# A change to a kernel

A Trainium2 kernel in raw Bass. Each change is traced through the code before it is run; then its result is given, and at the end why.

## The inputs

From the reference program:

~~~python
D_MODEL = 1024
BATCH = 1
SEQ = 512
DEPTH = 2
HEAD_DIM = 64
D_MIX = D_MODEL
DN_HEADS = 6
DN_WIDTH = DN_HEADS * HEAD_DIM
FX_HEADS = 6
FX_WIDTH = FX_HEADS * HEAD_DIM
POOL_GROUPS = 4
POOL_WIDTH = D_MIX - DN_WIDTH - FX_WIDTH
POOL_GROUP_DIM = POOL_WIDTH // POOL_GROUPS
POOL_WINDOWS = (2, 4, 8, 16)
CONV_WIDTH = 4
DN_CHUNK = 64
FX_BLOCK = 128
D_FF = 2816
N_EXPERTS = 8
TOP_K = 2
D_FF_EXPERT = 1536
N_DENSE = (DEPTH + 1) // 2
N_MOE = DEPTH // 2
EPS = 1e-6
N_IN = 4 * DN_WIDTH + 2 * DN_HEADS + 3 * FX_WIDTH + FX_HEADS + POOL_WIDTH
F32 = jnp.float32
DEPTH_2 = 1
CHUNK = 64
N_MEM = 256
A_HEADS = 8
A_HEAD_DIM = 64
A_WIDTH = A_HEADS * A_HEAD_DIM
DECAY_LORA = 64
AAA_LORA = 64
GATE_LORA = 128
LNX_EPS = 64e-5
B_BLOCKS = 8
B_WIDTH = 512
B_BLOCK_DIM = B_WIDTH // B_BLOCKS
B_CONV = 4
LRU_C = 8.0
X_HEADS = 4
X_HEAD_DIM = D_MODEL // X_HEADS
FFN_CONV = 3
NORM_EPS = 1e-6
RWKV_COLS = 3 * A_WIDTH + DECAY_LORA + AAA_LORA + GATE_LORA
_drawn_inputs = setup_inputs
def setup_inputs(seed=0):
    out = dict(first_inputs(seed))
    for name, value in second_inputs(seed + 1).items():
        if name != "x":
            out[name + "_2"] = value
    return out
def setup_inputs(seed=0):
    import zlib
    import numpy as np
    out = dict(_drawn_inputs(seed))
    spreads = {}
    factors = {'fx_qnorm': 3.849,
     'fx_knorm': 3.444,
     'b_in_2': 2.725,
     'k_k_2': 8.0,
     'k_a_2': 3.254,
     'lnx_g_2': 4.09,
     'lnx_b_2': 8.0,
     'conv_b_b_2': 3.892,
     'b_rg_a_2': 8.0,
     'b_rg_x_2': 8.0,
     'norm_x_g_2': 8.0,
     'norm_mem_g_2': 7.849,
     'ffn_conv_b_2': 33.618,
     'norm_ffn_g_2': 8.0}
    for name, (base, spread) in spreads.items():
        noise = np.random.default_rng([zlib.crc32(name.encode()), seed]).standard_normal(out[name].shape)
        drawn = base * np.exp(spread * noise) if base else spread * noise
        out[name] = __import__('jax').numpy.asarray(drawn.astype(out[name].dtype))
    for name, factor in factors.items():
        out[name] = (out[name] * factor).astype(out[name].dtype)
    return out
~~~

## The kernel

This version passes the check below. Parts that the changes do not touch are left out, as marked.

~~~python
import math
from contextlib import ExitStack
import concourse.bass as bass
from concourse import mybir
F32 = mybir.dt.float32
F32R = mybir.dt.float32r
ALU = mybir.AluOpType
ACT = mybir.ActivationFunctionType
AX = mybir.AxisListType
P = 128
T = 512
D = 1024
DT = D // P
TT = T // P
HD = 64
CH = 64
NCH = T // CH
EPS = 1e-6
BANK = 512
SLOT = 3 * DT * P
EARLY, EARLY_AT = DT // 2 * 3 * P, 223_200
class Machine:
# ... lines 23 to 26 left out
        self.all_banks = None
        self.free_sems, self.cleared_sems = [], []
    def name(self, what):
        self.phases += 1
        return f"{what}_{self.phases}"
# ... lines 32 to 37 stand in the diff
        self.m, self.nc, self.what, self.sems, self.tensors = m, m.nc, m.name(what), [], 0
    def sb(self, name, shape, dt=F32):
        self.tensors += 1
        return self.enter_context(self.nc.sbuf_tensor(f"{self.what}_{self.tensors}_{name}", shape, dt))
    def banks(self):
        return self.m.all_banks
    def sem(self, name):
        s = self.m.free_sems.pop() if self.m.free_sems else self.nc.alloc_semaphore(f"{name}_{self.what}_{len(self.sems)}")
# ... lines 46 to 64 left out
    rows, i = [], m.ins
# ... lines 66 to 90 left out
def setup_phase(m, persist):
# ... lines 92 to 96 left out
    m.ident = persist.sb("ident", [P, P])
    m.ones = persist.sb("ones", [P, P])
# ... lines 99 to 108 left out
    with Phase(m, "setup") as ph:
        stage = ph.sb("stage", [P, stages, P])
        xs, rows = ph.sb("xs", [P, TT, D]), ph.sb("rows", [P, 3 * P])
        ps = ph.banks()
# ... lines 113 to 128 left out
        def _(pool):
            pool.memset(stage[:, :, :], 0.0).then_inc(zeroed, 1)
            pool.memset(m.ident[:, :], 0.0).then_inc(const, 1)
            pool.memset(m.ones[:, :], 1.0).then_inc(const, 1)
# ... lines 133 to 138 left out
            pool.affine_select(out=m.ident[:, :], in_=m.ident[:, :], compare_op=ALU.not_equal, fill=1.0, base=0,
# ... lines 140 to 142 left out
        def _(sp):
# ... lines 144 to 148 left out
            m.early.load(sp, gate_sources(m, 0, slice(0, HALF)))
        jobs = [(m.xT[:, k, :], k, T) for k in range(DT)] + [(m.params[:, s * P:(s + 1) * P], s, P) for s in range(stages)]
        @block.tensor
        def _(pe):
            pe.wait_ge(const, 7)
            for t in range(TT):
                pe.wait_ge(x_landed[t], 16)
                for k in range(DT):
                    last = pe.transpose(ps[:, k, t * P:(t + 1) * P], xs[:, t, k * P:(k + 1) * P], m.ident[:, :])
# ... lines 158 to 160 left out
            for s in range(stages):
                pe.wait_ge(copied_odd if s % 2 else copied_even, s // 2 + 1)
                pe.transpose(ps[:, s, 0:P], stage[:, s, :], m.ident[:, :]).then_inc(turned, 1)
# ... lines 164 to 181 left out
class Deferred:
    def __init__(self, m, ph, ps, x, gain, hi, lo, n=T, full=None, rstd=None, keep=None):
# ... lines 184 to 229 left out
    def sum_up(self, pe):
        if not self.known:
            pe.wait_ge(self.added_all, 1)
            pe.matmul(self.sums, self.m.ones[:, :], self.sq[:, 0, :], start=True, stop=True).then_inc(self.summed, 1)
# ... lines 234 to 251 left out
class Split:
    late = ()
    weights_ahead = False
    def __init__(self, ph, tiles, hi, lo):
        self.tiles, self.hi, self.lo = tiles, hi, lo
        self.rounded, self.done = ph.sem("y_rounded"), ph.sem("y_done")
# ... lines 258 to 261 left out
    def rounded_tile(self, pe, t):
        pe.wait_ge(self.rounded, t + 1)
    def roots(self, act, weights):
        for t, y in enumerate(self.tiles):
            if t in self.weights_before:
                weights(act, self.weights_before[t])
            act.activation(self.hi[:, t, :], y, ACT.Copy).then_inc(self.rounded, 1)
    def scale(self, dve, weights):
        for t, y in enumerate(self.tiles):
            if t in self.weights_before:
                weights(dve, self.weights_before[t])
            dve.wait_ge(self.rounded, t + 1)
# ... lines 274 to 288 left out
class LateSplit(Split):
    late = (0, 1, 2)
    order = (4, 5, 6, 7, 3)
    def __init__(self, ph, z, logs, hi, lo):
        self.z, self.logs, self.hi, self.lo = z, logs, hi, lo
        self.rooted, self.scaled, self.rounded, self.done = (ph.sem(f"z_{n}") for n in ("rooted", "scaled", "rounded", "done"))
# ... lines 295 to 301 left out
    def round_tiles(self, act):
        for t in self.late:
            act.wait_ge(self.scaled, t + 1)
            act.activation(self.hi[:, t, :], self.z[:, t, :], ACT.Copy).then_inc(self.rounded, 1)
    def rest_tiles(self, dve):
# ... lines 307 to 309 left out
        for t in self.late:
            dve.wait_ge(self.rounded, t + 1)
# ... lines 312 to 320 left out
class Early:
    def __init__(self, m, at):
        self.tile = m.nc.alloc_sbuf_tensor_at("early", [P, EARLY], F32, offset=at)
        self.landed, self.sent = m.nc.alloc_semaphore("early_landed"), 0
    def load(self, sp, sources):
        kt, width, at = sources[0].shape[1], sum(src.shape[2] for src in sources), 0
        for src in sources:
            sp.dma_start(self.view(kt, width)[:, :, at:at + src.shape[2]], src).then_inc(self.landed, 16)
            at += src.shape[2]
            self.sent += 16
# ... lines 331 to 333 left out
    def __init__(self, groups, nf, load, hi, lo, dve, act=None, kt=DT, n=T, loads=(1, 1), after=None, tiles_a_group=1):
        self.groups, self.nf, self.load, self.hi, self.lo = groups, nf, load, hi, lo
        self.dve, self.act, self.kt, self.n, self.loads = dve, act, kt, n, loads
        self.after, self.tiles_a_group = after, tiles_a_group
# ... lines 338 to 370 left out
def dense_phase(m, make_jobs, what="dense", first=None, then=None, slot_size=SLOT):
    nc = m.nc
    with Phase(m, what) as ph:
# ... lines 374 to 376 left out
        ps = ph.banks()
        landed = [[ph.sem(f"landed{s}{q}") for q in range(2)] for s in range(2)]
        first = first and first(ph, ps[:, 7:8])
        rounded, split, full, taken = (ph.sem(s) for s in ("rounded", "split", "full", "taken"))
# ... lines 381 to 424 left out
        def _(sp):
            for j, job in enumerate(jobs):
                def body(i, k, j=j, job=job):
                    slot, unit, _ = place(j, i, k)
                    sp.wait_ge(split, unit * 2 + 2)
                    sources = job.load(i * 2 + k)
                    assert len(sources) == sum(job.loads)
                    for q in range(2):
                        first = 0
                        if q == 0 and is_early(j, i, k):
                            sp.nop().then_inc(landed[slot][q], 16)
# ... lines 436 to 441 left out
            if then:
                sp.wait_ge(split, 5)
# ... lines 444 to 450 left out
        def walk(eng, split_group, empty, before, then, at_first, after_second, extra, opened=None):
# ... lines 452 to 500 left out
        def _(act):
            def round_unit(j, i, k, halves=(0, 1)):
                slot, unit, land = place(j, i, k)
                act.wait_ge(full, unit + 1)
                for q in halves:
# ... lines 506 to 508 left out
                    act.activation(jobs[j].view(w_hi[slot], q), raw_view(j, i, k, q), ACT.Copy).then_inc(rounded, 1)
# ... lines 510 to 518 left out
            def round_part(act, n):
                if n == 0:
                    act.wait_ge(m.early.landed, early_landed)
                act.activation(part_of(jobs[0].view(w_hi[0], 0), n), part_of(raw_view(0, 0, 0, 0), n), ACT.Copy
                               ).then_inc(rounded if n else part_rounded, 1)
# ... lines 524 to 558 left out
        def _(pe):
# ... lines 560 to 605 left out
            for j, job in enumerate(jobs):
                def body(i, k, j=j, job=job):
# ... lines 608 to 629 left out
                    for tiles, f in [(tiles, f) for tiles in passes for f in range(job.nf)]:
# ... lines 631 to 655 left out
                        for t in tiles:
# ... lines 657 to 663 left out
                            cols = slice(at * P, (at + 1) * P)
# ... lines 665 to 681 left out
def swiglu_jobs(m, ph, ps, buffers, norm, gate, up, down, ft, first):
    hid_hi, hid_lo, s, h = buffers
    scaled, silu_done, h_done, h_rounded = (ph.sem(n) for n in ("scaled", "silu_done", "h_done", "h_rounded"))
    def load(g):
        return [k_major(gate)[:, :, bass.ds(g * P, P)], k_major(up)[:, :, bass.ds(g * P, P)]]
# ... lines 687 to 714 left out
    half = 11
# ... lines 716 to 725 left out
    m.before = persist.sb("before", [P, CH])
# ... lines 727 to 743 left out
def make_masks(m, pool, done):
# ... lines 745 to 753 left out
    halves = (slice(0, CH), slice(CH, P))
    for mask, base in ((m.upto, 0), (m.before, -1)):
        step(pool.memset(mask[:, :], 1.0))
        for half in halves:
# ... lines 758 to 760 left out
    for half in halves:
# ... lines 762 to 768 left out
        for half in halves:
# ... lines 770 to 776 left out
def chunk_phase(m, r):
# ... lines 778 to 780 left out
    with Phase(m, "chunk") as ph:
# ... lines 782 to 784 left out
        ps = ph.banks()
# ... lines 786 to 793 left out
        rows = lambda k: slice(k * HD, (k + 1) * HD)
        chunk = lambda t, half: slice(t * P + half * CH, t * P + (half + 1) * CH)
        cols = lambda p, k: slice(p * P + k * HD, p * P + (k + 1) * HD)
# ... lines 797 to 971 left out
def scan_and_read_phase(m, r, then):
# ... lines 973 to 977 left out
    with Phase(m, "scan") as ph:
        ps = ph.banks()
        u_full, u_new, s_full, s_dec, s_new, crossed, inside = (
# ... lines 981 to 983 left out
        rows = lambda k: slice(k * HD, (k + 1) * HD)
# ... lines 985 to 1098 left out
def turn_part(m, ph, ps, pairs, n=T, banks=8):
# ... lines 1100 to 1103 left out
        for k, (src, _, tile) in enumerate(tiles):
# ... lines 1105 to 1110 left out
        for k, (_, dst, tile) in enumerate(tiles):
# ... lines 1112 to 1125 left out
def plain_job(m, w, first, groups, nf, dst, hi=None, lo=None, **more):
    def load(g):
        return two_loads(k_major(w), g * (nf * P) + first, nf)
# ... lines 1129 to 1134 left out
    return Job(groups, nf, load, hi if hi is not None else m.act_hi, lo if lo is not None else m.act_lo, dve, n=more.get("n", T))
def add_job(m, w, ps, nf=2):
    def load(g):
        return two_loads(k_major(w), g * (nf * P), nf)
# ... lines 1139 to 1149 left out
def woven_phase(m, what, make_groups, first, make_aside):
    nc = m.nc
    with Phase(m, what) as ph:
# ... lines 1153 to 1156 left out
        ps = ph.banks()
# ... lines 1158 to 1160 left out
        rounded, split, full, taken = (ph.sem(s) for s in ("rounded", "split", "full", "taken"))
# ... lines 1162 to 1166 left out
        halves = [(g, k) for g in range(len(groups)) for k in range(2)]
        N = len(halves)
        bank = lambda g: 4 * (g % 2)
        early_landed = m.early.sent
        landed_by, total = [], [0, 0, 0]
        for h, (g, _) in enumerate(halves):
# ... lines 1173 to 1315 left out
        ph.sem(n) for n in ("tap", "conv", "silu", "squared", "summed", "logged", "rooted", "normed"))
    (fsquared, fsummed, flogged, frooted, fnormed) = (
        ph.sem(n) for n in ("fsquared", "fsummed", "flogged", "frooted", "fnormed"))
    g_act, g_dve, rows_done, spread, made, turned, kept = (
        ph.sem(n) for n in ("g_act", "g_dve", "rows_done", "spread", "made", "turned", "kept"))
# ... lines 1321 to 1377 left out
    def keep(act, n, dst, p, bank=7):
# ... lines 1379 to 1518 left out
        for rows, total in ((slice(0, HD), into), (slice(HD, P), src)):
# ... lines 1520 to 1597 left out
    def turn(pe, src, p, bank=7):
# ... lines 1599 to 1674 left out
        ph.sem(s) for s in ("v_turned", "v_kept", "even_copied", "even_own", "odd_own", "odd_keys"))
    scored, causal, topped, exped, inverse, normed, turned, kept, out_full, out_kept = (
        ph.sem(s) for s in ("scored", "causal", "topped", "exped", "inverse", "normed", "turned", "kept", "out_full", "out_kept"))
# ... lines 1678 to 1809 left out
def dn_core_phase(m, layer, r, fx, ready, then):
    nc = m.nc
    pairs, L = 3, 6
    with Phase(m, "core") as ph:
# ... lines 1814 to 1817 left out
        ps = ph.banks()
# ... lines 1819 to 1827 left out
        weighed, squared, summed, logged, rounded, split = (
            ph.sem(s) for s in ("weighed", "squared", "summed", "logged", "rounded", "split"))
# ... lines 1830 to 1832 left out
        rows = lambda k: slice(k * HD, (k + 1) * HD)
        chunk = lambda t, half: slice(t * P + half * CH, t * P + (half + 1) * CH)
        cols = lambda p, k: slice(p * P + k * HD, p * P + (k + 1) * HD)
# ... lines 1836 to 2027 left out
        def _(act):
# ... lines 2029 to 2051 left out
            for t, tile in reversed(list(enumerate(ready))):
                if t == 2:
                    act.wait_ge(attention.out_kept, attention.PAIRS)
                act.activation(m.act_hi[:, pairs + t, :], tile, ACT.Copy).then_inc(rounded, 1)
# ... lines 2056 to 2064 left out
            for p in range(pairs):
                act.wait_ge(summed, p + 1)
                act.wait_ge(weighed, p + 1)
                act.activation(r.y_t[:, p, :], ps[:, 4 + p, :], ACT.Ln, scale=1.0 / HD, bias=m.eps[:, 0:1]).then_inc(logged, 1)
        @block.vector
        def _(dve):
# ... lines 2071 to 2137 left out
            for n, (t, tile) in enumerate(reversed(list(enumerate(ready)))):
                dve.wait_ge(rounded, n + 1)
                dve.tensor_tensor(m.act_lo[:, pairs + t, :], tile, m.act_hi[:, pairs + t, :].bitcast(F32), ALU.subtract).then_inc(split, 1)
# ... lines 2141 to 2145 left out
            for p in range(pairs - 1):
                dve.wait_ge(y_kept, p + 1)
                dve.scalar_tensor_tensor(out=r.z_t[:, p, :], in0=r.y_t[:, p, :], scalar=col(m, f"dn_onorm_{layer}"), in1=r.z_t[:, p, :],
                                         op0=ALU.mult, op1=ALU.mult).then_inc(weighed, 1)
# ... lines 2150 to 2155 left out
            last.then_inc(weighed, 1)
def gate_sources(m, l, rows=slice(0, DT)):
# ... lines 2158 to 2184 left out
            r.last = s.sb("last", [P, 3, NCH])
# ... lines 2186 to 2216 left out
QUAD = P // 4
SLOTS = P + QUAD
ITEMS = (2 * T + EXPERTS * (SLOTS - 1)) // SLOTS
ITEM_COLS = 16
PICKED = 2 * P
ROUTE_AT = 181_248
class Route:
    EARLY = 6
    GAIN = "norm2_1"
    def __init__(self, m):
# ... lines 2227 to 2229 left out
        self.squared, self.added, self.weighted = (m.nc.alloc_semaphore(f"route_{n}") for n in ("squared", "added", "weighted"))
# ... lines 2231 to 2256 left out
def route_phase(m, route, x_tok, x_rows, place, lists, table, slots, spare, piece):
# ... lines 2258 to 2260 left out
    with Phase(m, "route") as ph:
# ... lines 2262 to 2278 left out
        mine, shift, before = (ph.sb(n, [P, N]) for n in ("mine", "shift", "before"))
        RUN, PROB, NTH, ONE = (slice(32 * q, 32 * q + E) for q in range(4))
        DEEP = 3 * 32 + E
        ps = ph.banks()
# ... lines 2283 to 2346 left out
        def _(pe):
# ... lines 2348 to 2378 left out
            for b, src in ((0, chosen), (7, chosen), (1, prob)):
                for t in range(TT):
                    last = pe.transpose(ps[0:E, b, t * P:(t + 1) * P], src[:, t, :], m.ident[:, :])
# ... lines 2382 to 2389 left out
            turn_identity(m, pe, ps[:, 5, 0:P], TURNS[1])
# ... lines 2391 to 2397 left out
            pe.matmul(ps[0:1, 7, N:N + 1], m.ones[0:E, 0:1], tiles[0:E, :], start=True, stop=True).then_inc(made, 1)
        @block.vector
        def _(dve):
# ... lines 2401 to 2449 left out
            step(dve.tensor_tensor_scan(run[0:E, :], m.ones[0:E, 0:1].to_broadcast([E, T]), ps[0:E, 0, :], 0.0, ALU.mult, ALU.add))
# ... lines 2451 to 2455 left out
            step(dve.tensor_copy(lists[:, :, :, 0], own_i[:, :, :]))
            step(dve.tensor_copy(slots[:, 0:P], ints[:, :]))
            step(dve.tensor_copy(slots[:, P:PICKED].rearrange("p (c n) -> p c n", c=4), more_ints[:, :, :]))
# ... lines 2459 to 2471 left out
            step(dve.tensor_copy(lists[:, :, :, 1], result(1)))
            step(dve.scalar_tensor_tensor(out=lists[:, :, :, 2], in0=result(2), scalar=float(T), in1=lists[:, :, :, 0],
# ... lines 2474 to 2476 left out
def experts_phase(m, x_rows, y_rows, place, lists, table, slots, spare, piece, then):
    nc = m.nc
    PAIRS = 3
    A, B = 2 * PAIRS, 4
    U = A + B
# ... lines 2482 to 2485 left out
        for half in group:
# ... lines 2487 to 2491 left out
    SLOT_A, SLOT_B = DT * BANK, 6 * BANK
    halves = lambda v: SLOT_A // 2 if v % U < A else SLOT_B // 2
# ... lines 2494 to 2498 left out
    with Phase(m, "experts") as ph:
# ... lines 2500 to 2506 left out
        pick, slot_weight = ph.sb("pick", [P, TT, PICKED]), ph.sb("slot_weight", [P, 2])
        of_slot, row_of_slot = ph.sb("of_slot", [P, 2, 3]), ph.sb("row_of_slot", [P, 2], mybir.dt.uint32)
        way_back, way_of_slot = ph.sb("way_back", [P, 4]), ph.sb("way_of_slot", [P, 3], mybir.dt.uint32)
        xg_o, h_o, y_o = ph.sb("xg_o", [QUAD, D]), ph.sb("h_o", [P, P]), ph.sb("y_o", [P, 2, P])
        xo, ho = ph.sb("xo", [P, DT, QUAD]), ph.sb("ho", [P, 2 * A, QUAD])
        xg = ph.sb("xg", [P, D])
        xg_hi, xg_lo = ph.sb("xg_hi", [P, DT, P], F32R), ph.sb("xg_lo", [P, DT, P], F32R)
# ... lines 2514 to 2527 stand in the diff
        block = ph.enter_context(nc.Block())
        four = lambda bank: ps[:, bank, :].rearrange("p (a n) -> p a n", a=4)
        turned_o = lambda: ps[:, 5, 0:P].rearrange("p (c s) -> p c s", c=4)
        turned_x = lambda: ps[:, 3, 0:DT * QUAD].rearrange("p (k s) -> p k s", k=DT)
        lists_of = lambda: ps[:, 3, 0:6].rearrange("p (o c) -> p o c", o=2)
        pieces = y_rows.rearrange("r (c n) -> (r c) n", n=P)
        def items(eng):
# ... lines 2535 to 2543 stand in the diff
                        dst = raw[ring][:, :].rearrange("p (o k n) -> p o k n", o=1, k=DT // 2)
                        rows = slice(q * (DT // 2), (q + 1) * (DT // 2))
                        sp.dma_start(dst[:, :, :, :], (gate, up)[c % 2][:, bass.ds(e, 1), rows, c // 2 * BANK:(c // 2 + 1) * BANK]
                                     ).then_inc(landed[ring], 16)
                    else:
                        half, part = down_units[c - A]
                        dst = raw[ring][:, 0:SLOT_B // 2].rearrange("p (o k n) -> p o k n", o=1, k=3)
                        rows = slice(3 * q, 3 * q + 3)
                        sp.dma_start(dst[:, :, :, :],
# ... lines 2553 to 2563 stand in the diff
                    load(i, v, e)
                load(i, U, sp.value_load(table[0:1, 1:][:, bass.ds(i, 1)], min_val=0, max_val=EXPERTS - 1))
            def load_back(c):
                for t in range(TT):
                    first_row = (1 + c) * T + t * P
# ... lines 2569 to 2571 left out
            sp.wait_ge(raw_used, n * HALVES + 14)
            load_back(0)
            sp.wait_ge(all_sent, 1)
            load_back(1)
            m.early.load(sp, then)
        def landed_by(i, half):
            before = sum(ring_of(g) == ring_of(half) for g in range(half))
            return i * (16 * USES[ring_of(half)]) + 16 * (before + 1)
# ... lines 2580 to 2592 stand in the diff
                pool.wait_ge(y_kept_second, n + 2)
                pool.sem_inc(y_asked, 1)
                pool.indirect_dma_start(y_rows[:, :], bass.IndirectOffsetOnAxis(ap=way_of_slot[:, 0:1], axis=0), y[:, :], None
                                        ).then_inc(y_landed, 16)
                pool.wait_ge(yo_kept, n * 2 + 4)
                pool.sem_inc(y_asked, 1)
                for half in range(2):
                    pool.indirect_dma_start(pieces, bass.IndirectOffsetOnAxis(ap=way_of_slot[:, 1 + half:2 + half], axis=0), y_o[:, half, :], None
                                            ).then_inc(y_landed, 16)
                pool.wait_ge(y_landed, n * 48 + 48)
                pool.sem_inc(y_free, 1)
# ... lines 2604 to 2607 left out
            pool.sem_inc(all_sent, 1)
        @block.scalar
        def _(act):
            def round_half(i, v, q):
                n = halves(v)
                ring = ring_of(2 * v + q)
                act.wait_ge(landed[ring], landed_by(i, 2 * v + q))
                if q == 0:
                    act.wait_ge(used, i * U + (v + 1))
                s = slice(q * n, (q + 1) * n)
# ... lines 2618 to 2631 stand in the diff
                    if v < A and v % 2 == 0:
# ... lines 2633 to 2638 stand in the diff
                    if v in (2, 4, 6):
                        j = v // 2 - 1
                        act.wait_ge(h_turned, i * PAIRS + (j + 2))
                        act.activation(ht_hi[:, 4 * j:4 * j + 4, :], four(2 + j % 2), ACT.Copy).then_inc(ht_rounded, 1)
                        act.activation(ho[:, 4 * j:4 * j + 4, :], turned_o(), ACT.Copy).then_inc(ho_done, 1)
                    if v == U - 2:
                        round_gathered(i + 1)
                        act.wait_ge(weighed, i + 1)
                        act.wait_ge(y_free, i + 1)
                        act.wait_ge(used, i * U + (U + 1))
                        act.activation(y[:, 0:BANK], ps[:, 6, :], ACT.Copy, scale=slot_weight[:, 0:1]).then_inc(y_kept_first, 1)
                act.wait_ge(raw_used, i * HALVES + (HALVES + 2 * (U - 1)))
                act.activation(y_o[:, 0, :], ps[:, 4, 0:P], ACT.Copy, scale=slot_weight[:, 1:2]).then_inc(yo_kept, 1)
        @block.vector
        def _(dve):
            def rest_half(i, v, q):
                n = halves(v)
                s = slice(q * n, (q + 1) * n)
# ... lines 2657 to 2672 stand in the diff
            dve.nop().then_inc(h_done, 1)
            dve.nop().then_inc(ht_done, 2)
            dve.nop().then_inc(y_kept_first, 1)
# ... lines 2676 to 2687 stand in the diff
                        dve.wait_ge(silu_o_done, i * PAIRS + v // 2)
                        dve.wait_ge(raw_used, i * HALVES + (HALVES + 2 * v))
                        dve.tensor_tensor(h_o[:, :], h_o[:, :], ps[:, 5, 0:P], ALU.mult).then_inc(h_done, 1)
# ... lines 2691 to 2697 stand in the diff
                        dve.tensor_copy(slot_weight[:, :], of_slot[:, :, 1]).then_inc(weighed, 1)
                        picks(bass.ds(i + 1, 1))
                    if v == 3:
                        dve.scalar_tensor_tensor(out=way_back[:, 0:2], in0=of_slot[:, :, 2], scalar=0.0, in1=spare[:, :],
                                                 op0=ALU.is_equal, op1=ALU.mult).then_inc(way_step, 1)
                        dve.wait_ge(way_step, i * 3 + 1)
                        dve.tensor_tensor(way_back[:, 0:2], way_back[:, 0:2], of_slot[:, :, 2], ALU.add).then_inc(way_step, 1)
                        dve.wait_ge(way_step, i * 3 + 2)
                        dve.scalar_tensor_tensor(out=way_back[:, 2:4], in0=way_back[:, 1:2].to_broadcast([P, 2]), scalar=float(DT),
                                                 in1=piece[:, :], op0=ALU.mult, op1=ALU.add).then_inc(way_step, 1)
                        dve.wait_ge(way_step, i * 3 + 3)
                        dve.wait_ge(y_free, i + 1)
# ... lines 2710 to 2716 stand in the diff
                        dve.wait_ge(used, i * U + (v + 3))
                        dve.wait_ge(silu_done, i * PAIRS + (j + 2))
                        dve.tensor_tensor(h[:, :], h[:, :], ps[:, 1, :], ALU.mult)
                    if v in (2, 4, 6):
                        j = v // 2 - 1
                        dve.wait_ge(ht_rounded, i * PAIRS + (j + 1))
                        dve.tensor_tensor(ht_lo[:, 4 * j:4 * j + 4, :], four(2 + j % 2), ht_hi[:, 4 * j:4 * j + 4, :].bitcast(F32),
                                          ALU.subtract).then_inc(ht_done, 1)
                    if v == U - 2:
                        rest_gathered(i + 1)
                dve.wait_ge(used, i * U + (U + 2))
                dve.tensor_scalar(y[:, BANK:D], ps[:, 7, :], slot_weight[:, 0:1], None, ALU.mult).then_inc(y_kept_second, 1)
                dve.wait_ge(raw_used, i * HALVES + (HALVES + 2 * U))
                dve.tensor_scalar(y_o[:, 1, :], ps[:, 5, 0:P], slot_weight[:, 1:2], None, ALU.mult).then_inc(yo_kept, 1)
            for n in range(2 * TT):
                t = n % TT
                cols = slice(t * P, (t + 1) * P)
                if n >= TT:
                    dve.wait_ge(tile_added, n - TT + 1)
                dve.wait_ge(tile_turned, n + 1)
                dve.tensor_tensor(m.xT[:, :, cols], m.xT[:, :, cols], ps[:, 2 * t:2 * t + 2, :].rearrange("p b (d n) -> p (b d) n", n=P),
                                  ALU.add).then_inc(tile_added, 1)
        @block.tensor
        def _(pe):
# ... lines 2741 to 2773 stand in the diff
                def rest_of_slots(v, x, first, begin, end):
                    kt = DT if v < A else 6
                    bank = 4 + (v % 2 if v < A else down_units[v - A][0])
                    for k in range(kt):
                        q, at = k // (kt // 2), k % (kt // 2) * BANK
                        for c in range(4):
                            last = pe.matmul(ps[c * QUAD:(c + 1) * QUAD, bank, 0:P], x[:, first + k, :],
                                             raw[ring_of(2 * v + q)][:, at + c * P:at + (c + 1) * P],
                                             start=begin and k == 0, stop=end and k == kt - 1, skip_group_check=True)
                        if at == (kt // 2 - 1) * BANK:
                            last.then_inc(raw_used, 1)
                def place_in(v):
                    if v < A:
                        return 0, True, True
                    part = down_units[v - A][1]
                    return 6 * part, part == 0, part == 1
                for v in range(U):
# ... lines 2791 to 2798 stand in the diff
                    else:
                        half, part = down_units[v - A]
                        if part == 0:
                            pe.wait_ge(y_kept_second if half else y_kept_first, i + 1)
                            pe.wait_ge(ht_done, i * PAIRS + 4)
                        else:
# ... lines 2805 to 2810 stand in the diff
                        pe.matmul(out, lhs[1][:, first + k, :], w_hi[slot][:, cols], start=begin and k == 0, stop=False)
# ... lines 2812 to 2818 stand in the diff
                        pe.wait_ge(ho_done, i * PAIRS + v // 2)
                    if v % 2:
                        for w in (v - 1, v):
                            rest_of_slots(w, xo if v < A else ho, *place_in(w))
                    if v == 2:
                        list_slots(i + 1)
                    if v in (2, 4, 6):
                        turn(v // 2 - 1)
# ... lines 2827 to 2833 stand in the diff
                        pe.wait_ge(yo_kept, n * 2 + 2)
                    if not c and t == TT - 1:
                        pe.wait_ge(y_kept_first, n + 1)
                        pe.wait_ge(y_kept_second, n + 1)
# ... lines 2838 to 2840 left out
                    for d in range(DT):
                        last = pe.transpose(ps[:, 2 * t + d // 4, (d % 4) * P:(d % 4 + 1) * P], rows_in[c][t][:, d * P:(d + 1) * P], m.ident[:, :])
                    last.then_inc(tile_turned, 1)
def moe_phase(m, route, then):
    x_rows = m.nc.dram_tensor("x_rows", [T, D], F32).ap()
    y_rows = m.nc.dram_tensor("y_rows", [3 * T, D], F32).ap()
    with Phase(m, "moe") as s:
        place, lists = s.sb("place", [P, TT, ITEM_COLS]), s.sb("lists", [P, TT, ITEM_COLS, 3])
        table, slots = s.sb("table", [1, ITEM_COLS + 1], mybir.dt.int32), s.sb("slots", [P, PICKED])
        spare, piece = s.sb("spare", [P, 2]), s.sb("piece", [P, 2])
        with Phase(m, "moe2") as s2:
            x_tok = s2.sb("x_tok", [P, TT, D])
            route_phase(m, route, x_tok, x_rows, place, lists, table, slots, spare, piece)
        experts_phase(m, x_rows, y_rows, place, lists, table, slots, spare, piece, then)
class SideTiles:
    def __init__(self, m, gain, rstd, weights, rows, at):
        place = lambda name, shape, offset: m.nc.alloc_sbuf_tensor_at(m.name(name), shape, F32, offset=offset)
        self.m, self.gain, self.rstd, self.weights, self.rows = m, gain, rstd, weights, rows
# ... lines 2859 to 2863 left out
        self.landed, self.stored = ([m.nc.alloc_semaphore(f"{n}{q}") for q in range(2)] for n in ("side_landed", "side_stored"))
        self.weighted, self.full, self.kept, self.scaled = (
            m.nc.alloc_semaphore(n) for n in ("side_weighted", "side_full", "side_kept", "side_scaled"))
    def load(self, sp, n):
        if n >= 2:
            sp.wait_ge(self.full, n - 1)
        sp.dma_start(self.w[n % 2][:, :, :], self.weights(n)).then_inc(self.landed[n % 2], 16)
# ... lines 2871 to 2876 left out
    def tensor(self, pe, ps, n, steps=range(DT)):
# ... lines 2878 to 2895 left out
def rg_part(m, ph, ps, px, py, hi, lo, rg_w, gx, mult, lora_kept):
# ... lines 2897 to 2902 left out
        ph.sem(s) for s in ("gelu", "out", "landed", "conv", "lam_a", "lam_v", "full", "sig", "v_done", "a_done"))
# ... lines 2904 to 2907 left out
    bank = lambda n: n % 6
# ... lines 2909 to 2918 left out
        for half in (slice(0, HD), slice(HD, P)):
            pe.matmul(ps[half, bank(n), :], w[half, j, :], xb[half, j, :], start=True, stop=True).then_inc(full, 1)
    def scalar(act, keep, keys):
# ... lines 2922 to 2926 left out
        act.activation(lam[:, :], lam[:, :], ACT.Ln, bias=m.ones[:, 0:1]).then_inc(lam_a, 1)
# ... lines 2928 to 2942 left out
        act.activation(px[:, :, :], mult[:, :, :], ACT.Ln, bias=m.ones[:, 0:1]).then_inc(a_done, 1)
# ... lines 2944 to 3030 left out
        ps = ph.banks()
# ... lines 3032 to 3082 left out
class LoraWeights:
    def __init__(self, m, at):
# ... lines 3085 to 3087 left out
        self.landed = m.nc.alloc_semaphore("lora_landed")
    def load(self, sp):
        i = self.m.ins
        sp.dma_start(self.wa[0:HD, :], i["w_lora_up_2"][0]).then_inc(self.landed, 16)
        sp.dma_start(self.wa[HD:P, :], i["a_lora_up_2"][0]).then_inc(self.landed, 16)
        sp.dma_start(self.wg[:, :], i["g_lora_up_2"][0]).then_inc(self.landed, 16)
def lora_part(m, ph, ps, rw, ld, a, g, lora):
# ... lines 3095 to 3098 left out
    def tensor(pe):
        pe.wait_ge(lora.landed, 48)
        for n in range(12):
            q, j = place(n)
            cols = slice(j * P, (j + 1) * P)
# ... lines 3104 to 3136 left out
        self.m, self.r, self.k, self.a, self.kk, self.b, self.rows = m, rw[:, 0:4], rw[:, 4:8], a, kk, b, bonus_rows
# ... lines 3138 to 3208 left out
        before = chunks(e[:, :, :])[:, :, :, 0:CH - 1].rearrange("p j c t -> p (j c) t")
# ... lines 3210 to 3222 left out
        ps = ph.banks()
# ... lines 3224 to 3263 left out
def rw_out_part(m, ph, ps, y, v, bonus, g, sq, hi, lo, rows, mem_hi, mem_lo, scratch):
    N = 4
    lnx_eps, mem_sum = ph.sb("lnx_eps", [P, 1]), ph.sb("mem_sum", [P, 2])
    (added, summed, centred, squared, logged, rooted, normed, shifted, gated, rounded, lo_done, weighed, eps_done) = (
        ph.sem(f"out_{s}") for s in ("added", "summed", "centred", "squared", "logged", "rooted", "normed", "shifted", "gated", "rounded",
                                     "lo_done", "weighed", "eps_done"))
    mem_landed, mem_squared, mem_logged, mem_rooted, mem_scaled, mem_turned, mem_rounded, mem_done = (
        ph.sem(f"mem_{s}") for s in ("landed", "squared", "logged", "rooted", "scaled", "turned", "rounded", "done"))
    bank = lambda j: ps[:, ASIDE_BANKS[j], :]
# ... lines 3273 to 3276 left out
    def gpsimd(pool):
        pool.memset(lnx_eps[:, :], 64e-5).then_inc(eps_done, 1)
        pool.wait_ge(added, N)
        for j in range(N):
            pool.tensor_tensor(v[:, j, :], v[:, j, :], bonus[:, j, :], ALU.mult).then_inc(weighed, 1)
# ... lines 3282 to 3368 left out
def bias_job(m, ph, ps, norm, w, first, groups, nf, dst, name, bias0):
    biased = ph.sem("biased")
    def load(g):
        return two_loads(k_major(w), g * (nf * P) + first, nf)
# ... lines 3373 to 3399 left out
            all_rows = s.sb("rows", [P, RW + 4 + 4 + 8, T])
# ... lines 3401 to 3437 left out
            r.last = s.sb("last", [P, 4, NCH])
# ... lines 3439 to 3453 left out
def merge_part(m, rw, bonus, g, rstd, mem_hi, mem_lo, h_at):
# ... lines 3455 to 3458 left out
    if True:
        with Phase(m, "merge") as s:
# ... lines 3461 to 3465 left out
            def jobs(ph, ps, norm):
# ... lines 3467 to 3470 left out
                def gate_job(dst, tile0):
                    def load(g):
                        return two_loads(k_major(w), g * (2 * P) + tile0 * P, 2)
# ... lines 3474 to 3484 left out
                def branch_job(w_branch, first, second):
                    def load(g):
                        return two_loads(k_major(w_branch), g * (2 * P), 2)
# ... lines 3488 to 3530 left out
        ps = ph.banks()
# ... lines 3532 to 3624 left out
def rows_job(m, w, first, x_hi, x_lo, dst, ps):
    NF = 2
    def load(g):
        return [k_major(w)[:, half * DT // 2:(half + 1) * DT // 2, bass.ds(g * (NF * P) + first, NF * P)] for half in range(2)]
# ... lines 3629 to 3654 left out
    half = 11
# ... lines 3656 to 3687 left out
class LastNorm:
    def __init__(self, m, gain):
# ... lines 3690 to 3692 left out
        self.squared, self.weighted, self.added = (m.nc.alloc_semaphore(f"last_{n}") for n in ("squared", "weighted", "added"))
# ... lines 3694 to 3709 left out
def final_phase(m, x, last):
    nc = m.nc
    sq, h = last.sq, last.h
    with Phase(m, "final") as ph:
        root_tok = ph.sb("root_tok", [P, TT])
        rows = ph.sb("rows", [P, TT, D])
        ps = ph.banks()
# ... lines 3717 to 3720 left out
        cols = lambda half: slice(half * BANK, (half + 1) * BANK)
# ... lines 3722 to 3778 left out
        m.all_banks = keep.enter_context(m.nc.psum_tensor("psum", [P, 8, BANK], F32))
# ... lines 3780 to 3786 left out
        last = LastNorm(m, "norm_final_g")
# ... lines 3788 to 3802 left out
~~~

## The check

Each version is built for the chip and then run in the instruction-level simulator with its race detector on. The run must end, and the outputs must be finite and agree with the reference within bounds. A version can fail by a data race, a semaphore race, a deadlock, NaN or inf, wrong values, a read of memory that it has not written, or a refusal by the build. The simulator fills memory that was never written with NaN and refuses most reads of bytes that still belong to an earlier tile.

## Change 1, to the kernel above

~~~diff
--- before.py
+++ after.py
@@ -32,6 +32,12 @@
 def turn_identity(m, pe, out, n):
     for _ in range(n):
         pe.transpose(out, m.ident[:, :], m.ident[:, :])
+def identity_quarters(m, pe, straight, crossed, n):
+    half = P // 2
+    for k in range(n):
+        rows, cols = slice(k % 2 * half, (k % 2 + 1) * half), slice(k // 2 % 2 * half, (k // 2 % 2 + 1) * half)
+        out = straight if rows == cols else crossed
+        pe.matmul(out[cols, 0:half], m.ident[rows, rows], m.ident[rows, rows], start=True, stop=True)
 class Phase(ExitStack):
     def __init__(self, m, what):
         super().__init__()
@@ -2514,14 +2520,15 @@
         h = ph.sb("h", [P, BANK])
         ht_hi, ht_lo = ph.sb("ht_hi", [P, 2 * A, P], F32R), ph.sb("ht_lo", [P, 2 * A, P], F32R)
         y = ph.sb("y", [P, D])
+        of_table = ph.sb("of_table", [P, 1])
         ps = ph.banks()
         landed = [ph.sem(f"landed{s}") for s in range(RING)]
-        (rounded, split, used, raw_used, picked, listed, list_kept, rows_asked, xg_turned, xg_rounded, xg_done, weighed, way_step, way_made,
+        (rounded, split, used, raw_used, picked, listed, list_kept, rows_asked, xg_turned, xg_rounded, xg_done, xo_turned, xo_done, weighed, way_step, way_made,
          yo_kept, silu_done, silu_o_done, h_done, h_turned, ht_rounded, ht_done, ho_done, y_kept_first, y_kept_second, y_asked, y_free, all_sent, tile_turned, tile_added) = (
             ph.sem(s) for s in ("rounded", "split", "used", "raw_used", "picked", "listed", "list_kept", "rows_asked", "xg_turned", "xg_rounded",
-                                "xg_done", "weighed", "way_step", "way_made", "yo_kept", "silu_done", "silu_o_done", "h_done", "h_turned", "ht_rounded", "ht_done", "ho_done",
+                                "xg_done", "xo_turned", "xo_done", "weighed", "way_step", "way_made", "yo_kept", "silu_done", "silu_o_done", "h_done", "h_turned", "ht_rounded", "ht_done", "ho_done",
                                 "y_kept_first", "y_kept_second", "y_asked", "y_free", "all_sent", "tile_turned", "tile_added"))
-        rows_landed, y_landed = (nc.alloc_semaphore(f"{n}_{ph.what}") for n in ("rows_landed", "y_landed"))
+        rows_landed, xo_landed, y_landed = (nc.alloc_semaphore(f"{n}_{ph.what}") for n in ("rows_landed", "xo_landed", "y_landed"))
         back_landed = [[ph.sem(f"back_landed{c}{t}") for t in range(TT)] for c in range(2)]
         rows_in = [[raw[ring][:, :].rearrange("p (t n) -> p t n", t=2)[:, t, :] for ring in rings for t in range(2)]
                    for rings in ((ring_of(12), ring_of(13)), (ring_of(15), ring_of(16)))]
@@ -2535,9 +2542,9 @@
             return eng.value_load(table[0:1, ITEM_COLS:ITEM_COLS + 1], min_val=1, max_val=ITEMS)
         @block.sync
         def _(sp):
-            def load(i, v, e):
+            def load(i, v, e, halves=(0, 1)):
                 c = v % U
-                for q in range(2):
+                for q in halves:
                     ring = ring_of(2 * v + q)
                     sp.wait_ge(raw_used, i * HALVES + (HALVES + last_use(2 * v + q) + 1))
                     if c < A:
@@ -2553,11 +2560,13 @@
                                      down[:, bass.ds(e, 1), part, rows, half * BANK:(half + 1) * BANK]).then_inc(landed[ring], 16)
             first = sp.value_load(table[0:1, 0:1], min_val=0, max_val=EXPERTS - 1)
             load(0, 0, first)
-            sp.wait_ge(rows_landed, 2 * 16)
             with sp.Fori(0, items(sp)) as i:
                 expert = lambda: sp.value_load(table[0:1, bass.ds(i, 1)], min_val=0, max_val=EXPERTS - 1)
                 e = expert()
-                for v in range(1, A):
+                load(i, 1, e, (0,))
+                sp.wait_ge(rows_landed, i * 16 + 16)
+                load(i, 1, e, (1,))
+                for v in range(2, A):
                     load(i, v, e)
                 e = expert()
                 for v in range(A, U):
@@ -2580,13 +2589,16 @@
         @block.gpsimd
         def _(pool):
             def fetch(n):
-                pool.wait_ge(list_kept, n * 2 + 2)
-                pool.wait_ge(xg_turned, n * 3 + 3)
+                pool.wait_ge(list_kept, 2 if isinstance(n, int) else n * 2 + 4)
+                pool.wait_ge(xg_turned, n * 2 + 2)
                 pool.sem_inc(rows_asked, 1)
                 pool.indirect_dma_start(xg[:, :], None, x_rows[:, :], bass.IndirectOffsetOnAxis(ap=row_of_slot[:, 0:1], axis=0)
                                         ).then_inc(rows_landed, 16)
+                if isinstance(n, int):
+                    pool.wait_ge(list_kept, 4)
+                pool.wait_ge(xo_turned, n + 1)
                 pool.indirect_dma_start(xg_o[:, :], None, x_rows[:, :], bass.IndirectOffsetOnAxis(ap=row_of_slot[0:QUAD, 1:2], axis=0)
-                                        ).then_inc(rows_landed, 16)
+                                        ).then_inc(xo_landed, 16)
             def send(n):
                 pool.wait_ge(way_made, n + 1)
                 pool.wait_ge(y_kept_first, n + 2)
@@ -2618,14 +2630,13 @@
                 act.activation(w_hi[v % 2][:, s], raw[ring][:, 0:n], ACT.Copy).then_inc(rounded, 1)
             def round_gathered(n):
                 for b in range(2):
-                    act.wait_ge(xg_turned, n * 3 + (b + 4))
+                    act.wait_ge(xg_turned, n * 2 + (b + 3))
                     act.activation(xg_hi[:, 4 * b:4 * b + 4, :], four(b), ACT.Copy).then_inc(xg_rounded, 1)
-                act.wait_ge(xg_turned, n * 3 + 6)
-                act.activation(xo[:, :, :], turned_x(), ACT.Copy).then_inc(xg_done, 1)
             round_half(0, 0, 0)
             round_half(0, 0, 1)
             round_gathered(0)
             with act.Fori(0, items(act)) as i:
+                act.activation(of_table[:, :], m.ones[:, 0:1], ACT.Silu)
                 for v in range(U):
                     round_half(i, v + 1, 0)
                     round_half(i, v + 1, 1)
@@ -2633,6 +2644,9 @@
                         act.wait_ge(used, i * U + (v + 3))
                         act.wait_ge(h_turned, i * PAIRS + (v // 2 + 1))
                         act.activation(h[:, :], ps[:, 0, :], ACT.Silu).then_inc(silu_done, 1)
+                    if v == 0:
+                        act.wait_ge(xo_turned, i + 2)
+                        act.activation(xo[:, :, :], turned_x(), ACT.Copy).then_inc(xo_done, 1)
                     if v < A and v % 2:
                         act.wait_ge(raw_used, i * HALVES + (HALVES + 2 * v))
                         act.activation(h_o[:, :], ps[:, 4, 0:P], ACT.Silu).then_inc(silu_o_done, 1)
@@ -2657,16 +2671,21 @@
                 dve.wait_ge(rounded, i * (2 * U) + (2 * v + q + 1))
                 dve.tensor_tensor(w_lo[v % 2][:, s], raw[ring_of(2 * v + q)][:, 0:n], w_hi[v % 2][:, s].bitcast(F32),
                                   ALU.subtract).then_inc(split, 1)
-            def rest_gathered(n):
-                for b in range(2):
+            def rest_gathered(n, banks=(0, 1)):
+                for b in banks:
                     dve.wait_ge(xg_rounded, n * 2 + (b + 1))
                     dve.tensor_tensor(xg_lo[:, 4 * b:4 * b + 4, :], four(b), xg_hi[:, 4 * b:4 * b + 4, :].bitcast(F32),
                                       ALU.subtract).then_inc(xg_done, 1)
             def picks(column):
                 for t in range(TT):
                     dve.tensor_scalar(pick[:, t, :], slots[:, :], place[:, t, column], None, ALU.is_equal).then_inc(picked, 1)
+            def keep_first_list():
+                for o in range(2):
+                    dve.wait_ge(listed, o + 1)
+                    dve.tensor_copy(row_of_slot[:, o:o + 1], lists_of()[:, o, 0:1]).then_inc(list_kept, 1)
+                    dve.tensor_copy(of_slot[:, o, :], lists_of()[:, o, :]).then_inc(list_kept, 1)
             def keep_list(n):
-                dve.wait_ge(listed, n + 1)
+                dve.wait_ge(listed, n + 2)
                 dve.tensor_copy(of_slot[:, :, :], lists_of()).then_inc(list_kept, 1)
                 dve.tensor_copy(row_of_slot[:, :], lists_of()[:, :, 0]).then_inc(list_kept, 1)
             dve.nop().then_inc(split, 4)
@@ -2676,12 +2695,14 @@
             dve.nop().then_inc(y_kept_second, 1)
             dve.nop().then_inc(yo_kept, 2)
             dve.nop().then_inc(y_free, 1)
-            dve.nop().then_inc(xg_turned, 3)
+            dve.nop().then_inc(xg_turned, 2)
+            dve.nop().then_inc(xo_turned, 1)
             picks(slice(0, 1))
-            keep_list(0)
+            keep_first_list()
             rest_half(0, 0, 0)
+            rest_gathered(0, (0,))
             rest_half(0, 0, 1)
-            rest_gathered(0)
+            rest_gathered(0, (1,))
             with dve.Fori(0, items(dve)) as i:
                 for v in range(U):
                     if v in (2, 4, 6):
@@ -2691,7 +2712,7 @@
                     rest_half(i, v + 1, 0)
                     rest_half(i, v + 1, 1)
                     if v == 0:
-                        dve.wait_ge(list_kept, i * 2 + 2)
+                        dve.wait_ge(list_kept, i * 2 + 4)
                         dve.wait_ge(y_kept_second, i + 1)
                         dve.wait_ge(y_kept_first, i + 1)
                         dve.wait_ge(yo_kept, i * 2 + 2)
@@ -2710,7 +2731,8 @@
                         dve.tensor_copy(way_of_slot[:, 1:3], way_back[:, 2:4])
                         dve.tensor_copy(way_of_slot[:, 0:1], way_back[:, 0:1]).then_inc(way_made, 1)
                         dve.wait_ge(weighed, i + 1)
-                        dve.wait_ge(rows_landed, i * 32 + 32)
+                        dve.wait_ge(rows_landed, i * 16 + 16)
+                        dve.wait_ge(xo_landed, i * 16 + 16)
                         keep_list(i + 1)
                     if v < A and v % 2:
                         j = v // 2
@@ -2741,33 +2763,38 @@
             def list_slots(n):
                 pe.wait_ge(picked, n * TT + TT)
                 for t in range(TT):
-                    pe.matmul(ps[:, 3, 0:3], pick[:, t, 0:P], lists[:, t, bass.ds(n, 1), :], start=t == 0, stop=t == TT - 1)
+                    last = pe.matmul(ps[:, 3, 0:3], pick[:, t, 0:P], lists[:, t, bass.ds(n, 1), :], start=t == 0, stop=t == TT - 1)
+                if isinstance(n, int):
+                    last.then_inc(listed, 1)
                 for t in range(TT):
                     last = pe.matmul(ps[:, 3, 3:6], pick[:, t, P:PICKED], lists[:, t, bass.ds(n, 1), :], start=t == 0, stop=t == TT - 1)
                 last.then_inc(listed, 1)
             def turn_rows(n):
-                pe.wait_ge(rows_landed, n * 32 + 32)
+                pe.wait_ge(rows_landed, n * 16 + 16)
                 for b in range(2):
                     for d in range(4 * b, 4 * b + 4):
                         last = pe.transpose(ps[:, b, (d % 4) * P:(d % 4 + 1) * P], xg[:, d * P:(d + 1) * P], m.ident[:, :])
                     last.then_inc(xg_turned, 1)
+            def turn_rest(n):
+                pe.wait_ge(xo_landed, n * 16 + 16)
                 for d in range(DT):
                     last = pe.transpose(ps[:, 3, d * QUAD:(d + 1) * QUAD], xg_o[:, d * P:(d + 1) * P], m.ident[0:QUAD, 0:QUAD])
-                last.then_inc(xg_turned, 1)
+                last.then_inc(xo_turned, 1)
             pe.nop().then_inc(used, 2)
             pe.nop().then_inc(raw_used, HALVES)
             pe.nop().then_inc(h_turned, 1)
             pe.nop().then_inc(silu_done, 1)
             turn_identity(m, pe, ps[:, 7, 0:P], 6)
             list_slots(0)
-            turn_identity(m, pe, ps[:, 7, 0:P], 56)
+            identity_quarters(m, pe, ps[:, 7, 0:P], ps[:, 6, 0:P], 24)
+            turn_identity(m, pe, ps[:, 7, 0:P], 16)
             turn_rows(0)
             with pe.Fori(0, items(pe)) as i:
                 def turn(j):
                     pe.wait_ge(h_done, i * PAIRS + (j + 2))
                     pe.wait_ge(ht_done, i * PAIRS + (j + 1))
                     if j == 1:
-                        pe.wait_ge(list_kept, i * 2 + 4)
+                        pe.wait_ge(list_kept, i * 2 + 6)
                     for a in range(4):
                         pe.transpose(ps[:, 2 + j % 2, a * P:(a + 1) * P], h[:, a * P:(a + 1) * P], m.ident[:, :])
                     pe.transpose(ps[:, 5, 0:P], h_o[:, :], m.ident[:, :]).then_inc(h_turned, 1)
@@ -2791,8 +2818,6 @@
                     slot = v % 2
                     kt = DT if v < A else 6
                     first, begin, end = place_in(v)
-                    if v == 0:
-                        pe.wait_ge(xg_done, i * 3 + 3)
                     if v < A:
                         pe.wait_ge(h_done if v % 2 else silu_done, i * PAIRS + (v // 2 + 1))
                         out, lhs = ps[:, v % 2, :], (xg_hi, xg_lo)
@@ -2805,6 +2830,8 @@
                             pe.wait_ge(ht_done, i * PAIRS + PAIRS + 2)
                         out, lhs = ps[:, 6 + half, :], (ht_hi, ht_lo)
                     for k in range(kt):
+                        if v == 0 and k % 4 == 0:
+                            pe.wait_ge(xg_done, i * 2 + (k // 4 + 1))
                         if k % (kt // 2) == 0:
                             pe.wait_ge(split, i * (2 * U) + (2 * v + k // (kt // 2) + 5))
                         cols = slice(k * BANK, (k + 1) * BANK)
@@ -2812,7 +2839,10 @@
                         pe.matmul(out, lhs[0][:, first + k, :], w_lo[slot][:, cols], start=False, stop=False)
                         last = pe.matmul(out, lhs[0][:, first + k, :], w_hi[slot][:, cols], start=False, stop=end and k == kt - 1)
                     last.then_inc(used, 1)
+                    if v == 0:
+                        turn_rest(i)
                     if v == 1:
+                        pe.wait_ge(xo_done, i + 1)
                         pe.wait_ge(yo_kept, i * 2 + 2)
                     if v in (3, 5, 7):
                         pe.wait_ge(silu_o_done, i * PAIRS + v // 2)
@@ -2827,7 +2857,8 @@
                     if v == A + 1:
                         turn_rows(i + 1)
             n = items(pe)
-            pe.wait_ge(xg_done, n * 3 + 3)
+            pe.wait_ge(xg_done, n * 2 + 2)
+            pe.wait_ge(xo_landed, n * 16 + 16)
             for c in range(2):
                 for t in range(TT):
                     if not c and t == TT - 2:
~~~

### Trace

1. Hunks in order.
 - `identity_quarters` is new: 64x64 matmuls of `m.ident` into two given banks.
 - `of_table` [P, 1] is new; semaphores `xo_turned`, `xo_done` and `xo_landed` are new.
 - SP: `load` takes `halves`; the wait on `rows_landed` moves into the loop, between the halves of unit 1.
 - Pool `fetch`: new `list_kept` and `xg_turned` counts; `xg_o` now signals `xo_landed`.
 - ACT: `xo` is copied from bank 3 at v == 0; a Silu into `of_table` opens each trip.
 - DVE: `keep_first_list` replaces `keep_list(0)`; `rest_gathered` takes banks; counts change.
 - PE: `list_slots(0)` increments `listed` twice; `turn_rest(i)` splits from `turn_rows`; waits on `xg_done` move inside the k loop; warm-up matmuls change.

2. `identity_quarters(m, pe, ps[:, 7, 0:P], ps[:, 6, 0:P], 24)`. By hand: k=0 has rows 0:64 and writes bank 7 partitions 0:64; k=1 has rows 64:128 and writes bank 6 partitions 0:64; k=2 has rows 0:64 and writes bank 6 partitions 64:128; k=3 has rows 64:128 and writes bank 7 partitions 64:128. Do two row tiles meet in one bank and quadrant? Each row tile keeps its own partitions in each bank, so no quadrant is shared. The unchanged `pe.matmul(ps[half, bank(n), :], w[half, j, :], xb[half, j, :]...)` has the same form. Operands are 64x64 SBUF slices of `ident`, which was written in setup. The results are never read. Legal.

3. `of_table`: ACT writes it and nobody reads it; the input is `m.ones`, memset in setup. Only ACT writes it. It adds 4 bytes per partition.

4. `xg_turned`: the DVE nop gives 2. `fetch(0)` waits for 2. `turn_rows(0)` takes it to 3 and 4; `round_gathered(0)` waits for `n * 2 + (b + 3)` = 3, 4. `fetch(1)` waits for 4, that is `turn_rows(0)` complete, so `xg` is free. Trip n: `turn_rows(n)` ends at 2n+4 and `fetch(n+1)` waits for 2n+4. Agrees.

5. `xo_turned`: the nop gives 1. `fetch(0)` waits for 1; `turn_rest(0)` gives 2; ACT waits for `i + 2` = 2; `fetch(1)` waits for 2. `xo_done` after trip i is i+1, and PE waits for `i + 1` after v=1, before `rest_of_slots(0, xo…)` and before `list_slots(i + 1)` writes bank 3 at v=2. Does ACT overwrite `xo` while PE still reads it? The last `xo` use is at v=5 of the earlier trip, earlier in the PE queue than `turn_rest(i)`, whose completion ACT awaits; the skill's TensorE page says matmuls complete in program order. Closed.

6. `xg_done` is now 2 per trip. PE at v=0 waits for `i*2+1` at k=0 and `i*2+2` at k=4. After the first, bank 0 has been read by ACT and DVE, so PE may write `ps[:, 0, :]`, while bank 1 may still be read. PE writes bank 1 only at v=1, after the second wait. DVE's `rest_half(0,0,0)`, `rest_gathered(0,(0,))`, `rest_half(0,0,1)` need `rounded` 1, `xg_rounded` 1, `rounded` 2, and ACT yields all three with no wait on DVE beyond the seeded `used` 2. The PE exit wait `n*2+2` matches.

7. Deadlock question at v=0: ACT first does `round_half(i,1,*)` and Silu, then waits for `xo_turned` i+2. PE reaches `turn_rest(i)` after v=0, needing `xo_landed` 16(i+1), from Pool's `fetch(i)`. For i=0 that needs `list_kept` 4, which DVE supplies before its loop. For i ≥ 1 it needs `turn_rest(i-1)` and `keep_list(i)` at v=3 of the earlier trip. No cycle shows. SP's `rows_landed` i*16+16 also comes from `fetch(i)`, before the loads of unit 1's second half. The Pool loop that calls `fetch` and `send` is left out; no guess is made about it.

8. `list_kept`: the first list gives four increments, 1 to 4: row 0, of 0, row 1, of 1. `fetch(0)` waits for 2, then 4; DMA reads column 0 of `row_of_slot` while DVE writes column 1, disjoint bytes. `keep_list(1)` gives 6; `fetch(1)` waits for 1*2+4 = 6; PE at j == 1 waits for i*2+6 = 6; DVE at v == 0 waits for i*2+4 = 4. `keep_list(i+1)` overwrites `row_of_slot` only after `rows_landed` and `xo_landed` of trip i. Counts agree.

9. `listed`: `list_slots(0)` gives 1 after the first four matmuls and 2 after the next four; `keep_list(1)` waits for 1+2 = 3, which `list_slots(1)` supplies. Numerically right. What do the engines touch between 1 and 2? PE: `pe.matmul(ps[:, 3, 0:3], pick[:, t, 0:P] …)`, then `last.then_inc(listed, 1)`, and with no wait four more `pe.matmul(ps[:, 3, 3:6], …)`. DVE: `dve.wait_ge(listed, 1)`, then `tensor_copy(row_of_slot[:, 0:1], lists_of()[:, 0, 0:1])` and `tensor_copy(of_slot[:, 0, :], lists_of()[:, 0, :])`, where `lists_of` is `ps[:, 3, 0:6]`. Both sit in bank 3, all four quadrants. The columns differ (0:3 against 3:6), so no value is shared, but the PSUM page of the Trainium skill says a TensorE write and a VectorE read in one bank and quadrant collide at disjoint columns too, and that the guard must be by bank.

10. Does anything close it? The only DVE wait is `listed` ≥ 1; PE waits on nothing from DVE between the groups; `picked` ≥ 4 came before both. Before the change `keep_list(0)` waited for the single increment after both groups, so DVE read a quiet bank. The second group follows at once on PE, exactly when DVE wakes. The overlap is the purpose of the edit.

11. Remaining bank 3 uses: `turn_rest(0)` comes after `xo_landed`, hence after `list_kept` 4, so DVE's reads are over. `turn(1)` writes bank 3 after `list_kept` i*2+6; the next `turn_rest(i+1)` follows the down units' `ht_done` i*3+4 wait, so its readers are done. Bank 6 and 7 warm-up writes precede every y use.

12. Weighing: counters, lifetimes and the new gather split close. The one open place is bank 3 in the prologue, where DVE reads list 0 while PE writes list 1 with nothing ordering them; it is met early. The doubt is whether the checker judges by bank or by bytes; by bytes the version would pass, the riskiest access then being `turn_rest` on bank 3, closed by `pe.wait_ge(xo_landed, …)`. The forecast is a PSUM bank conflict.

Verdict before the run: it fails with a data race (chance of passing: 35 in 100).

### Result

The version failed with a data race.

~~~text
PsumBankConflict: PSUM bank conflict (core 0): DVE READ(psum) and the earlier PE WRITE(psum) both use PSUM bank 3, partitions 0-31, and nothing orders them: the earlier instruction is PE instruction #6078 and engine DVE is only synchronized with PE instructions through #6074.
Prior Instruction I-11531 :  PE Matmult out=[dt.float32@psum_set+1539:[[4096, 128], [1, 3]]] in=[dt.float32@moe_20_2_lists_set+144:[[192, 128], [1, 3]], dt.float32@experts_23_12_pick_set+896:[[1024, 128], [1, 128]]] start_tensor_calc=False stop_tensor_calc=True tile_size=(128, 128) tile_position=(0, 0)  update:S[rooted_proj_6_24]++1
Current Instruction I-11254 : DVE TensorCopy wait:S[rooted_proj_6_24]>=1 out=[dt.uint32@experts_23_15_row_of_slot_set:[[2, 128], [1, 1]]] in=[dt.float32@psum_set+1536:[[4096, 128], [1, 1]]]  update:S[logged_proj_6_23]++1
~~~

## Trying a fix

Steps 9 and 10 found this fault: DVE's read of bank 3 is the `row_of_slot` copy of `keep_first_list`, PE's earlier write is a `ps[:, 3, 0:3]` matmul, and PE #6078 lies past #6074, the last that DVE is synchronized with. A repair must keep PE off bank 3 until both copies of list 0 are done.

~~~diff
--- before.py
+++ after.py
@@ -2767,4 +2767,5 @@
                 if isinstance(n, int):
                     last.then_inc(listed, 1)
+                    pe.wait_ge(list_kept, 2)
                 for t in range(TT):
                     last = pe.matmul(ps[:, 3, 3:6], pick[:, t, P:PICKED], lists[:, t, bass.ds(n, 1), :], start=t == 0, stop=t == TT - 1)
~~~

PE now starts list 1 only after DVE's two list 0 copies, and `fetch(0)` can still begin at the same count 2. DVE needs only `listed` 1 for those copies, so no cycle forms; counts and space stay as they were. The weak point is the printed message: the prior instruction wrote columns 0:3 and itself increments, so the detector's numbering needs a second look. A fault hidden later in the loop is the other risk. Chance of passing: 77 in 100.

The patched version passed the check.

The run confirms that `pe.wait_ge(list_kept, 2)` closes the conflict; the patched version was not run on a chip. The patch cures the fault and gives up the overlap of DVE's list 0 copies with PE's second group. Not "a `ps[:, 3, 0:3]` matmul", nor "columns 0:3": the write at psum+1539 is `ps[:, 3, 3:6]`. "A repair must" is too strong: letting DVE wait for `listed` 2 before its first copy, so that it reads after both groups, would serve too.

## Why change 1 failed

Two engines that use one PSUM bank and quadrant must be ordered even at disjoint columns: the PSUM page of the Trainium skill states it, and the message matches it. Before the change, one `listed` increment after both groups protected DVE's reads. Inside the loop it still does. A chip would be harmed when the accesses overlap: the page gives `PSUM_COLLISION`, status 1004 and mostly wrong reads.

The trace in hindsight. Steps 9 and 10 decided it, and the forecast of a PSUM bank conflict was right. One clause of step 6 is false on recount: `xg_rounded` 1 also needs ACT's wait for `xg_turned` 3, which rests on `fetch(0)` and so on DVE's `list_kept` 2, and the seed of `used` comes from PE; DVE gives `list_kept` 2 earlier in its own queue, so the step's conclusion holds. Step 12's doubt, whether the checker "judges by bank or by bytes", is settled: by bank and partitions, since the columns 0 and 3 to 5 do not overlap. Step 7 left the Pool loop unseen and said so. No second fault showed in the patched version.

To carry over. When an increment is moved earlier, between two matmul groups, so that a reader can start sooner, check whether the later group still writes the reader's PSUM bank and quadrant; disjoint columns do not separate them.
